# A change to a kernel

A Trainium2 kernel in raw Bass. Each change is traced through the code before it is run; then its result is given, and at the end why.

## The inputs

From the reference program:

~~~python
D_MODEL = 1024
BATCH = 1
SEQ = 256
DEPTH = 2
N_MIXERS = 2
N_A_LAYERS = (DEPTH + 1) // 2
N_B_LAYERS = DEPTH // 2
EPS = 1e-6
HG_HEADS = 6
HG_KDIM = 128
HG_VDIM = 128
HG_CHUNK = 64
HG_F = HG_HEADS * HG_KDIM
HG_V = HG_HEADS * HG_VDIM
MLA_HEADS = 6
MLA_Q_LORA = 384
MLA_KV_LORA = 256
MLA_NOPE = 128
MLA_ROPE = 64
MLA_QK = MLA_NOPE + MLA_ROPE
MLA_VDIM = 128
ROPE_THETA = 10000.0
Q_BLOCK = 128
MEM_LEN = 256
MEM_HEADS = 4
MEM_HDIM = 64
MEM_W = MEM_HEADS * MEM_HDIM
MIX_W = 768
OUT_W = MIX_W + MEM_W
HG_IN_W = 2 * HG_F + 2 * HG_V + MEM_W
MLA_IN_W = MLA_Q_LORA + MLA_KV_LORA + MLA_ROPE + MEM_W
D_FF = 2816
CONV_W = 3
DEPTH_2 = 1
CHUNK = 64
D_PLE = 256
D_CONV = 512
CONV_WIDTH = 31
N_HEADS_GLA = 4
D_GLA_K = 256
D_GLA_V = 512
HEAD_K = D_GLA_K // N_HEADS_GLA
HEAD_V = D_GLA_V // N_HEADS_GLA
GATE_RANK = 16
GATE_TAU = 16.0
D_MIX = D_CONV + D_GLA_V
D_IN = 2 * D_CONV + 2 * D_GLA_K + 2 * D_GLA_V + GATE_RANK
_drawn_inputs = setup_inputs
def setup_inputs(seed=0):
    out = dict(first_inputs(seed))
    for name, value in second_inputs(seed + 1).items():
        if name != "x":
            out[name + "_2"] = value
    return out
def setup_inputs(seed=0):
    import zlib
    import numpy as np
    out = dict(_drawn_inputs(seed))
    spreads = {}
    factors = {'mix_norm_g': 3.113,
     'mem_norm_g': 8.0,
     'mem_q_norm_g': 8.0,
     'mem_k_norm_g': 8.0,
     'conv_b': 2.706,
     'hg_out_norm_g': 4.366,
     'mla_qa_norm_g': 8.0,
     'mla_kva_norm_g': 8.0,
     'mla_q_norm_g': 8.0,
     'mla_k_norm_g': 8.0,
     'ffn1_norm_2': 3.646,
     'conv_b_2': 17.719,
     'conv_ln_g_2': 128.215,
     'conv_ln_b_2': 200.0,
     'gate_b_2': 5.132,
     'gla_norm_2': 31.392,
     'ffn2_norm_2': 27.147,
     'ple_norm_2': 200.0,
     'ffn_norm_g': 3.608,
     'mix_norm_2': 3.178,
     'gate_w_up_2': 2.836,
     'p_2': 4.297,
     'ple_w_gate_2': 6.14,
     'ple_w_proj_2': 4.305}
    for name, (base, spread) in spreads.items():
        noise = np.random.default_rng([zlib.crc32(name.encode()), seed]).standard_normal(out[name].shape)
        drawn = base * np.exp(spread * noise) if base else spread * noise
        out[name] = __import__('jax').numpy.asarray(drawn.astype(out[name].dtype))
    for name, factor in factors.items():
        out[name] = (out[name] * factor).astype(out[name].dtype)
    return out
~~~

## The kernel

This version passes the check below. Parts that the changes do not touch are left out, as marked.

~~~python
from contextlib import ExitStack
import numpy as np
import concourse.bass as bass
from concourse import mybir
F32 = mybir.dt.float32
F32R = mybir.dt.float32r
BF16 = mybir.dt.bfloat16
I32 = mybir.dt.int32
U8 = mybir.dt.uint8
ALU = mybir.AluOpType
ACT = mybir.ActivationFunctionType
AX = mybir.AxisListType.X
P = 128
S = 256
T = S // P
D = 1024
KT = D // P
EPS = 1e-6
UNIT = 3072
PIECE = UNIT // 3
NC3 = UNIT // KT
SLOTS = 3
D_FF = 2816
CH = D_FF // P
FFN_UNITS = CH + 1
HEADS = 6
HW = HEADS * P
MEM_HEADS, MEM_HD, MEM_W = 4, 64, 256
# ... lines 29 to 35 stand in the diff
U_F = 0
U_MEM0 = 2
U_Q = 4
U_I = 6
# ... lines 40 to 48 left out
U_FFN2 = U_FFN1 + FFN_UNITS
U_IN2 = U_FFN2 + FFN_UNITS
U_OUT2 = U_IN2 + 7
U_FFN3 = U_OUT2 + 3
U_PROJ = U_FFN3 + FFN_UNITS
# ... lines 54 to 72 left out
NM = MX + P
# ... lines 74 to 83 left out
class Count:
    def __init__(self, sem):
        self.sem, self.n, self.turn, self.per = sem, 0, None, 0
    def inc(self, ins):
        ins.then_inc(self.sem, 1)
        self.n += 1
        return self.n
    def at(self, n):
        return n if self.turn is None else self.turn * self.per + n
# ... lines 93 to 97 left out
def build(nc, stream, vectors, masks, x_in, mem_in, pos_in, ple_in, fin_in, out):
    with ExitStack() as ctx:
# ... lines 100 to 102 left out
        def sem(name):
            if name not in sems:
                sems[name] = ctx.enter_context(nc.semaphore(name))
            return sems[name]
        raw = sb("raw", [P, SLOTS, UNIT])
        w_hi = sb("w_hi", [P, SLOTS, UNIT], F32R)
        w_lo = sb("w_lo", [P, SLOTS, UNIT], F32R)
        x = sb("x", [P, T, D])
        h_both = sb("h_both", [P, KT, 2, S], F32R)
        h_hi, h_lo = h_both[:, :, 0, :], h_both[:, :, 1, :]
# ... lines 113 to 117 left out
        msk = sb("msk", [P, NM], U8)
        zero = sb("zero", [P, P], BF16)
        trig = sb("trig", [P, 2, T, HALF])
        small = sb("small", [P, 208])
        mk_flat = sb("mk_sq", [P, T * MEM_W])
        arena = sb("arena", [P, 9984])
        ps = ctx.enter_context(nc.psum_tensor("ps", [P, 8, 512], F32))
        def V(name, i=0, n=1):
            a, w = _cols[name]
            return vec[:, a + i:a + i + n]
# ... lines 128 to 140 left out
        sq_out, rb = A(7168, 4, 512), A(5632, S)
        NORM = small[:, 200:202]
# ... lines 143 to 161 left out
        C_FACTOR, Q_SCALE, K_SCALE = small[:, 160:164], small[:, 164:166], small[:, 166:168]
# ... lines 163 to 176 left out
        ga, gs, glu, cy = A(0, 4, S), A(1024, 4, S), A(2048, 4, S + TAPS - 1), A(3192, 4, S)
        gq, gk, glr = A(4216, 2, S), A(4728, 2, S), A(5240, S)
        gv, gr, la = A(5496, T, 512), A(6520, T, 512), A(7544, T, 256)
# ... lines 180 to 182 left out
        ep, en, ec, qd = [A(512 * i, 2, S) for i in range(4)]
        kd, ke = A(7544, 2, S), mk_sq
        qu, ku = gq, gk
        csq = A(2048, 4, S)
        q7, k7 = A(8056, 2, P), A(8312, 2, P)
        gA = [room(kflat, 512 * i, (4, P)) for i in range(2)]
# ... lines 189 to 196 left out
        rings = [sem(f"raw_loaded{i}") for i in range(SLOTS)]
        s_hi, s_lo, s_used = sem("hi_ready"), sem("lo_ready"), sem("unit_used")
        s_evac, s_chain = sem("unit_evacuated"), sem("dve_chain")
        FFNS = ((U_FFN0, "cw0"), (U_FFN1, "cw1"), (U_FFN2, None), (U_FFN3, None))
        UP0 = (0, CH, None, None)
        FFN_NORM = (1, 3, 4, 6)
# ... lines 203 to 215 left out
            return sem("half_free"), n if r is None else r * 6 + n
        def part_at(r, i, j):
            return parts(r, i, j) + 1
# ... lines 219 to 225 stand in the diff
        PROJ_BANKS = (4, 2, 1, 3)
# ... lines 227 to 240 stand in the diff
        def left(v, m):
            return v.rearrange("p h (b z m) -> p (h b) z m", z=2, m=m)[:, :, 0, :]
        block = ctx.enter_context(nc.Block())
        @block.sync
        def _(sp):
# ... lines 246 to 261 left out
            def turns(a, b):
                with sp.Fori(0, b - a) as i:
                    for s in range(SLOTS):
                        u = a * SLOTS + SLOTS + s
                        sp.wait_ge(s_lo, i * 9 + (3 * (u - SLOTS) + 3))
                        sp.dma_start(raw[:, s, :], stream[bass.ds(i * SLOTS + u, 1)].rearrange("a p n -> p (a n)"))\
                            .then_inc(rings[s], 16)
            def one(u):
                sp.wait_ge(s_lo, (u - SLOTS) * 3 + 3)
                sp.dma_start(raw[:, u % SLOTS, :], stream[SWAPPED.get(u, u)]).then_inc(rings[u % SLOTS], 16)
            at = 1
            for a, b in ((U_UQ // SLOTS, U_UKV // SLOTS + 1), (U_OUT2 // SLOTS, (U_OUT2 + 2) // SLOTS + 1)):
# ... lines 274 to 276 left out
                at = b
# ... lines 278 to 286 left out
        def _(pool):
            pool.memset(zero[:, :], 0.0).then_inc(sem("zero_set"), 1)
            pool.wait_ge(sem("memT_lo_done"), 2)
            pool.memset(A(4608, HEADS * S), 0.0).then_inc(sem("r_zero"), 1)
# ... lines 291 to 296 stand in the diff
        @block.tensor
        def _(pe):
            def pieces(u, end):
                return u * 3 + -(-end // PIECE)
            def three(o, lh, ll, rh, rl, start, stop):
                pe.matmul(o, lh, rh, start=start, stop=False, skip_group_check=True)
                pe.matmul(o, lh, rl, start=False, stop=False, skip_group_check=True)
                return pe.matmul(o, ll, rh, start=False, stop=stop, skip_group_check=True)
            def full(o, l, r, start=True, stop=True):
                return pe.matmul(o, l, r, start=start, stop=stop, skip_group_check=True)
            def rows(u, c0, n, banks, ah, al, kts=KT, width=NC3, col=0, norm=None, part=None):
                s = u % SLOTS
                for k in range(*(part or (0, kts))):
                    r = slice(k * width + c0, k * width + c0 + n)
                    if k == 0 or pieces(u, r.stop) > pieces(u, r.stop - width):
                        pe.wait_ge(s_lo, pieces(u, r.stop))
                    if norm is not None and k == 2:
                        turn_rest(norm)
                    if norm is not None:
                        pe.wait_ge(sem("hT_ready"), KT * norm + k + 1)
# ... lines 317 to 321 left out
            def cols(u, j, o, norm=None):
                s = u % SLOTS
                for k in range(KT):
                    r = slice(k * NC3 + j * P, k * NC3 + j * P + P)
                    if k == 0 or pieces(u, r.stop) > pieces(u, r.stop - NC3):
                        pe.wait_ge(s_lo, pieces(u, r.stop))
                    if norm is not None:
                        pe.wait_ge(sem("hT_ready"), KT * norm + k + 1)
                    m = three(o, w_hi[:, s, r], w_lo[:, s, r], h_hi[:, k, :], h_lo[:, k, :], k == 0, k == KT - 1)
                return m
            def norm(i):
                if i:
                    warm(WARM)
                for k in range(KT):
                    for t in range(T):
                        if k == 0:
                            pe.wait_ge(sem("factors_done"), T * EARLY.index(i) + t + 1)
                        m = full(ps[:, 4 + k // 2, (k % 2) * S + t * P:(k % 2) * S + (t + 1) * P],
                                 x[:, t, k * P:(k + 1) * P], diag[:, t, :])
                    if k % 2:
                        m.then_inc(sem("xT_ready"), 1)
            def kt_major(u, ah, al, ready, banks=(0, 1, 2, 3), norm=None, units=((0, 1, 2), (3, 4, 5), (6, 7)),
                         midway=None):
                def part(k, e, s, n, start, last):
# ... lines 346 to 375 left out
            def turn_rest(i):
                pe.wait_ge(sem("hT_ready"), KT * i + 4)
                turn(i, 2)
                turn(i, 3)
# ... lines 380 to 391 left out
            def spread(i):
                pe.wait_ge(sem("late_factors"), LATE.index(i) + 1)
                for t in range(T):
                    m = full(ps[:, 7, t * P:(t + 1) * P], NORM[:, t:t + 1].to_broadcast([P, P]), ident)
                m.then_inc(sem("rb_ready"), 1)
            def ffn(i):
                U0, n0 = FFNS[i][0], i * CH
# ... lines 399 to 435 left out
                        pe.wait_ge(sem("hT_ready"), KT * FFN_NORM[i] + k + 1)
# ... lines 437 to 572 left out
                        pe.wait_ge(sem("hT_ready"), k + 1)
# ... lines 574 to 669 left out
            def c_transposes(i0, i1):
                for i in range(i0, i1):
                    src = cq[:, :, i * P:(i + 1) * P] if i < 3 else ckv[:, :, (i - 3) * P:(i - 2) * P]
# ... lines 673 to 696 left out
            def head_S(h):
# ... lines 698 to 700 left out
                bank = ps[:, h % 2, :]
# ... lines 702 to 733 left out
            rows(U_UQ, 384, 384, (6, 0), y_hi, y_lo, 3, 768).then_inc(s_used, 1)
# ... lines 735 to 738 left out
            keys_values(2, (7, 1)).then_inc(s_used, 1)
            pe.wait_ge(s_evac, EV[U_UQ])
            head_S(0)
            pe.wait_ge(sem("k_sums"), 2)
            rows(R_UQ1, 0, 384, (6, 5), y_hi, y_lo, 3, 384).then_inc(s_used, 1)
            pe.wait_ge(s_evac, EV[R_UKV])
            head_T(1)
            for i in range(2, HEADS + 1):
# ... lines 747 to 749 left out
                if i == 2:
                    pe.wait_ge(s_evac, EV[R_UQ1])
# ... lines 752 to 769 left out
                    pe.wait_ge(sem("mla_e_done"), HEADS)
                if k == 4:
                    ma_transposes(1)
# ... lines 773 to 787 stand in the diff
                    pe.wait_ge(s_evac, EV[U_IN2 + 2])
                    for t in range(T):
                        m = full(ps[:, 7, t * 256:(t + 1) * 256], glr[:, t * P:(t + 1) * P], V("gup", 0, 256))
                    m.then_inc(sem("gate_ready"), 1)
            def conv(a, b):
                for n in range(a, b):
                    i, tap = PE_TAPS[n]
                    pe.wait_ge(sem("tap_ready"), n + 1)
                    o = ps[:, 5, (3 - i) * S:(4 - i) * S]
                    full(o, tapd[:, n % 7, :], glu[:, i, tap:tap + S], tap == 0,
                         tap == (TAPS if i == 3 else SHARED) - 1).then_inc(sem("tap_used"), 1)
            pe.wait_ge(sem("la_done"), 1)
            for f in range(2):
                for t in range(T):
                    m = full(ps[:, 6, f * S + t * P:f * S + (t + 1) * P], la[:, t, f * P:(f + 1) * P], tri)
            m.then_inc(sem("cum_ready"), 1)
            pe.wait_ge(sem("glu3_ready"), 1)
            def pair_scores(bank, lhs, rhs):
                for par in range(2):
                    r = slice(par * 64, par * 64 + 64)
                    for f in range(2):
                        for t in range(T):
                            tt = slice(t * P, (t + 1) * P)
# ... lines 811 to 836 stand in the diff
                for h in range(G_HEADS):
                    par, f = h % 2, h // 2
                    o, hs = ps[:, 6 + t, h * P:(h + 1) * P], slice(h * P, (h + 1) * P)
                    if t:
# ... lines 841 to 847 stand in the diff
                    for n, pair in enumerate((1, 0)):
                        pe.wait_ge(sem("go_done"), n + 1)
                        for h in (2 * pair, 2 * pair + 1):
                            for t in range(T):
# ... lines 852 to 857 stand in the diff
                        m = full(ps[:, 7, 0:S], ones, cy[:, i, :], i == 0, i == 3)
                    m.then_inc(sem("mean_ready"), 1)
                elif at == 2:
# ... lines 861 to 865 left out
                elif at == 3:
# ... lines 867 to 870 left out
                pe.wait_ge(sem("y_ready"), KT * 2 + at + 1)
# ... lines 872 to 874 left out
            for k in range(2):
                pe.wait_ge(s_lo, pieces(U_PROJ, (k + 1) * D))
# ... lines 877 to 883 left out
            m.then_inc(s_used, 1)
            pe.wait_ge(sem("hT_ready"), KT * 7 + KT)
# ... lines 886 to 890 left out
            for k in range(KT):
                pe.wait_ge(s_lo, pieces(U_GATE + k // 3, (k % 3) * D + D))
# ... lines 893 to 901 left out
        def _(act):
            evac = Count(s_evac)
            def copy(o, i, scale=1.0):
                return act.activation(o, i, ACT.Copy, scale=scale)
# ... lines 906 to 918 left out
            def split(u):
                for p in range(3):
                    hi(None, u, p)
            def unit(u, *moves):
                split(u + 2)
                evac_only(u, *moves)
            def evac_only(u, *moves):
                act.wait_ge(s_used, u + 1)
                for move in moves[:-1]:
                    move()
                evac.inc(moves[-1]())
            def norm_a(i, between=None):
                for b in range(4 if i else 2):
                    t, half = LAST[b] if i else (0, b)
                    r = slice(half * 512, half * 512 + 512)
                    if i:
                        act.wait_ge(sem("x_done"), 4 * (i - 1) + b + 1)
                    elif b == 0:
                        act.wait_ge(sem("x_loaded0"), 16)
                    c = 2 * t + half
                    act.activation(junk[:, t, r], x[:, t, r], ACT.Square, scale=D ** -0.5,
                                   accum_out=small[:, c:c + 1]).then_inc(sem("ss_done"), 1)
                if between:
                    hi(None, between, 2)
            def late_norm(i, gain):
                def square(n):
# ... lines 945 to 947 left out
                    act.activation(sq_out[:, n, :], x[:, t, half * 512:half * 512 + 512], ACT.Square, scale=D ** -0.5,
                                   accum_out=small[:, c:c + 1]).then_inc(sem("ss_done"), 1)
                def high(k):
                    act.wait_ge(sem("xT_ready"), 4 * i + k // 2 + 1)
                    copy(h_hi[:, k, :], ps[:, XT_BANK[k % 4], (k // 4) * S:(k // 4) * S + S], V(gain, k)).then_inc(sem("h_hi_done"), 1)
# ... lines 953 to 955 left out
                    high(k)
                square(2)
                square(3)
# ... lines 959 to 965 stand in the diff
                    if k == 4 and midway:
                        midway()
                    act.wait_ge(sem("xT_ready"), 4 * i + k // 2 + 1)
                    copy(h_hi[:, k, :], ps[:, 4 + k // 2, (k % 2) * S:(k % 2) * S + S], V(gain, k)).then_inc(sem("h_hi_done"), 1)
            def ffn(i):
                (U0, cw), n0 = FFNS[i], i * CH
                def at(r, n, per=3):
                    return n if r is None else r * per + n
                def body(r, j):
                    g = j % 3
                    if cw:
# ... lines 977 to 979 left out
                        if whole(r, i, j):
                            act.wait_ge(sem("up_ready"), at(r, n0 + j + 1))
# ... lines 982 to 984 left out
                        for z in range(2):
                            act.wait_ge(*product_done(r, i, j, z))
                            act.activation(cv[:, g, z * S:(z + 1) * S], tu[:, g, z * S:(z + 1) * S], ACT.Identity,
                                           scale=w(4 * z + 2), bias=w(4 * z + 3)).then_inc(sem("ev_done"), 1)
                        if r is not None or j < CH - 1:
                            hi(r, U0 + j + 2, 1)
                        act.wait_ge(sem("conv_done"), at(r, n0 + j + 1))
                        act.activation(sa[:, g, :], cv[:, g, 0:S], ACT.Silu).then_inc(sem("silu_done"), 1)
                    else:
                        both = whole(r, i, j)
                        if both:
                            act.wait_ge(sem("up_ready"), at(r, n0 + j + 1))
# ... lines 997 to 1002 left out
                        act.activation(sa[:, g, :], tu[:, g, 0:S], ACT.Silu).then_inc(sem("silu_done"), 1)
# ... lines 1004 to 1060 left out
            act.activation(memn[:, 0:4, :].rearrange("p a b -> p (a b)"), mem[:, 0, :], ACT.Square,
                           scale=D ** -0.5, accum_out=small[:, 6:7]).then_inc(sem("mss_done"), 1)
# ... lines 1063 to 1109 left out
            def tok(dst, b, n, a=0, col=0):
                return [lambda t=t: copy(dst[:, t, a:a + n], ps[:, b + t, col:col + n]) for t in range(T)]
            def normed(dst, banks, n):
                return [lambda t=t: copy(dst[:, t, 0:n], ps[:, banks[t], 0:n], NORM[:, t:t + 1]) for t in range(T)]
# ... lines 1114 to 1159 left out
            act.wait_ge(sem("late_factors"), LATE.index(2) + 1)
# ... lines 1161 to 1178 left out
            def query_sums(banks, g, junk_):
                def one(t, h):
                    i, a = q_stat(t, 2 * g + h), h * QK
                    return act.activation(junk_[2 * t + h], ps[:, banks[t], a:a + QK], ACT.Square,
                                          scale=Q_SCALE[:, t:t + 1], accum_out=small[:, i:i + 1])
# ... lines 1184 to 1204 left out
            def head_E(h):
# ... lines 1206 to 1210 left out
                for t, (o, a, b) in enumerate(((p[:, 0, :], 0, P), (v, P, 3 * P))):
                    f = q_factor(t, h)
                    m = act.activation(o, ps[:, h % 2, a:b], ACT.Exp, bias=small[:, 96 + c + t:97 + c + t],
                                       scale=small[:, f:f + 1], accum_out=small[:, 112 + c + t:113 + c + t])
# ... lines 1215 to 1232 left out
            act.wait_ge(s_evac, EV[U_UQ])
            head_T(0)
            hi(None, U_OUT1, 0)
            act.wait_ge(s_used, R_UKV + 1)
            evac.inc(keys_values(2, (7, 1)))
            head_E(0)
            act.wait_ge(s_evac, EV[R_UKV])
            act.wait_ge(s_used, R_UQ1 + 1)
# ... lines 1241 to 1264 left out
            late_norm(3, "ffn1")
            hi(None, U_OUT1 + 4, 1)
            hi(None, U_OUT1 + 4, 2)
            ffn(1)
            late_norm(4, "ffn2")
# ... lines 1270 to 1293 stand in the diff
            act.activation(g_abs, g_abs, ACT.Exp, scale=-1.0).then_inc(sem("ga2"), 1)
            act.wait_ge(sem("ga2"), 1)
            act.activation(g_abs, g_abs, ACT.Ln, bias=1.0).then_inc(sem("g_ln_done"), 1)
            def tap_diags(a, b):
                for n in range(a, b):
                    i, tap = PE_TAPS[n]
                    if n >= 7:
# ... lines 1301 to 1307 stand in the diff
            act.activation(ep, cum, ACT.Exp, scale=1.0 / 16)
# ... lines 1309 to 1329 stand in the diff
                    i = t * G_HEADS + h
# ... lines 1331 to 1343 stand in the diff
            for n, i in enumerate(GLA_ORDER[4:]):
                act.wait_ge(sem("yn_done"), n + 1)
                act.activation(csq[:, i, :], cy[:, i, :], ACT.Silu, scale=V("lng", i), bias=V("lnb", i)).then_inc(sem("cs_done"), 1)
                act.wait_ge(sem("cs_done"), n + 1)
                copy(y_hi[:, i, :], csq[:, i, :]).then_inc(sem("y_hi_done"), 1)
            split(U_OUT2 + 3)
            hi(None, U_OUT2 + 4, 0)
            late_norm(6, "ffn3")
            hi(None, U_OUT2 + 4, 1)
            hi(None, U_OUT2 + 4, 2)
            ffn(3)
            act.wait_ge(sem("pleT_ready"), 1)
            copy(y_hi[:, 3:5, :].rearrange("p a b -> p (a b)"), ps[:, 7, :]).then_inc(sem("ple_hi_done"), 1)
# ... lines 1357 to 1364 left out
            act.wait_ge(sem("late_factors"), LATE.index(7) + 1)
            def end_sigmoid(n):
                t, half = ENDS[n]
                act.wait_ge(sem("gate_sum"), n + 1)
                act.activation(sg[:, t, half * 512:half * 512 + 512], ps[:, GATE_BANKS[2 * t + half], :], ACT.Sigmoid,
                               scale=NORM[:, t:t + 1]).then_inc(sem("sg_done"), 1)
# ... lines 1371 to 1387 left out
        def _(dve):
            chain = Count(s_chain)
# ... lines 1390 to 1392 left out
            def lo(r, u, p):
                if u >= UNITS:
                    return
                n = 3 * u + p + 1
                dve.wait_ge(s_hi, n if r is None else r * 9 + n)
                s = u % SLOTS
                a = extent(u, p) if r is None else slice(p * PIECE, (p + 1) * PIECE)
                dve.tensor_tensor(w_lo[:, s, a], raw[:, s, a], w_hi[:, s, a], ALU.subtract).then_inc(s_lo, 1)
            def split(u):
                for p in range(3):
                    lo(None, u, p)
# ... lines 1404 to 1423 left out
            def norm_a(i, between=None):
# ... lines 1425 to 1441 left out
            def norm_b(i, gain, midway=None):
                for k in range(KT):
                    if k == 4 and midway:
                        midway()
                    dve.wait_ge(sem("h_hi_done"), 8 * i + 2 * (k // 2) + 2)
                    m = dve.scalar_tensor_tensor(h_lo[:, k, :], ps[:, 4 + k // 2, (k % 2) * S:(k % 2) * S + S],
                                                 V(gain, k), h_hi[:, k, :], ALU.mult, ALU.subtract)
                    m.then_inc(sem("hT_ready"), 1)
            def residual(i, u, parts, scale=1.0):
                for n in parts:
                    t, half = LAST[n]
                    r = slice(half * 512, half * 512 + 512)
                    if n < 3:
                        dve.wait_ge(sem("sum_ready"), 3 * i + n + 1)
                    else:
                        dve.wait_ge(s_used, u + 1)
                    dve.scalar_tensor_tensor(x[:, t, r], ps[:, 2 * t + half, :], scale, x[:, t, r],
                                             ALU.mult, ALU.add).then_inc(sem("x_done"), 1)
            def late_norm(i, gain, u, scale=1.0, piece=None):
                for k in range(KT):
                    if k in (0, 2):
                        residual(i - 1, u, (k, k + 1), scale)
                    if k == 0 and piece is not None:
                        lo(None, piece, 0)
                    dve.wait_ge(sem("h_hi_done"), 8 * i + k + 1)
                    m = dve.scalar_tensor_tensor(h_lo[:, k, :], ps[:, XT_BANK[k % 4], (k // 4) * S:(k // 4) * S + S],
                                                 V(gain, k), h_hi[:, k, :], ALU.mult, ALU.subtract)
                    m.then_inc(sem("hT_ready"), 1)
            def late_factors(i):
                dve.wait_ge(sem("ss_done"), 4 * i + 2)
                v = small[:, 192:196].rearrange("p (t h) -> p t h", h=2)
                link(dve.scalar_tensor_tensor(small[:, 196:198], v[:, :, 0], EPS, v[:, :, 1], ALU.add, ALU.add))
                rsqrt(NORM, None, 2, small[:, 196:198], small[:, 198:200], done=sem("late_factors"))
            def ffn(i):
                (U0, cw), n0 = FFNS[i], i * CH
                def at(r, n, per=3):
                    return n if r is None else r * per + n
                def body(r, j):
# ... lines 1480 to 1494 left out
                    if cw:
                        marks = []
                        for tap in (1, 0):
                            for z in range(2):
# ... lines 1499 to 1502 left out
                                if tap:
                                    dve.wait_ge(sem("ev_done"), at(r, 2 * (n0 + j) + z + 1, 6))
                                else:
                                    dve.wait_ge(s_chain, chain.at(marks[z]))
# ... lines 1507 to 1514 left out
                        dve.wait_ge(s_chain, chain.at(marks[2]))
# ... lines 1516 to 1521 left out
                    dve.wait_ge(sem("silu_done"), at(r, n0 + j + 1))
                    if r is None and j == CH - 1:
# ... lines 1524 to 1533 left out
                        lo(None, U0 + j + 2, 2)
                        return
                    dve.tensor_tensor(gg[:, g, :], sa[:, g, :], other, ALU.mult).then_inc(sem("gate_done"), 1)
                    lo(r, U0 + j + 2, 2)
                    dve.wait_ge(sem("g_hi_done"), at(r, n0 + j + 1))
                    dve.tensor_tensor(y_lo[:, g, :], gg[:, g, :], y_hi[:, g, :], ALU.subtract).then_inc(sem("g_lo_done"), 1)
                    lo(r, U0 + j + 3, 0)
# ... lines 1541 to 1547 stand in the diff
                    chain.enter(r, 9 if cw else 0)
                    for j in range(LOOP, LOOP + 3):
                        body(r, j)
# ... lines 1551 to 1559 stand in the diff
            def mem_keys(l):
                src = mk_tok[l]
                dve.wait_ge(s_evac, EV[(U_MEM0, U_MEM1)[l]])
                link(dve.tensor_tensor(mk_sq, src, src, ALU.mult))
                head_sums(mk_sq, 8, MEM_HD)
                rsqrt(*stat(8), scale=1.0 / MEM_HD)
                v = src.rearrange("p t (h w) -> p (t h) w", w=MEM_HD)
                dve.tensor_tensor(v, v, small[:, 72:80].unsqueeze(2).to_broadcast([P, 8, MEM_HD]), ALU.mult).then_inc(sem("mk_done"), 1)
            def ma_queries(l):
# ... lines 1569 to 1573 left out
                dve.tensor_tensor(v, v, small[:, 72:80].unsqueeze(2).to_broadcast([P, 8, MEM_HD]), ALU.mult).then_inc(sem("ma_q_done"), 1)
# ... lines 1575 to 1696 left out
            def place(l):
                m = 1 << l
                for half in range(2):
                    n = 2 * l + half
                    dve.wait_ge(sem("level_ready"), n + 1)
                    if l < LEVELS - 1:
                        dst = hA[:, 6 * half:6 * half + 6, :].rearrange("p a (b z m) -> p a b z m", z=2, m=m)[:, :, :, 1, :]
# ... lines 1704 to 1847 left out
            def head_S(h):
                dve.wait_ge(sem("mla_s_ready"), h + 1)
                c, f = 2 * (h % 2), q_factor(0, h) - h % 2
                bank = ps[:, h % 2, :].rearrange("p (a b) -> p a b", b=P)
# ... lines 1852 to 1875 left out
            for i in range(1, HEADS + 3):
# ... lines 1877 to 1890 left out
                if i == HEADS + 1:
                    lo(None, U_OUT1 + 1, 0)
            ma_maxima(1)
            lo(None, U_OUT1 + 1, 1)
            mem_attention(1)
            late_norm(3, "ffn1", U_OUT1 + 2, 1.0, U_OUT1 + 4)
            late_factors(3)
            lo(None, U_OUT1 + 4, 1)
            lo(None, U_OUT1 + 4, 2)
            ffn(1)
            late_norm(4, "ffn2", U_FFN1 + CH, 1.0, U_FFN2 + 1)
            late_factors(4)
# ... lines 1903 to 1915 stand in the diff
                    w, g_ = V("dw", i * TAPS + tap), glu[:, i, tap:tap + S]
                    if tap == TAPS - 1:
                        m = dve.tensor_scalar(cy[:, i, :], g_, w, V("db", i), ALU.mult, ALU.add)
                    else:
                        dve.wait_ge(s_chain, last[i])
                        m = dve.scalar_tensor_tensor(cy[:, i, :], g_, w, cy[:, i, :], ALU.mult, ALU.add)
                    last[i] = chain.inc(m)
# ... lines 1923 to 1948 stand in the diff
            split(U_IN2 + 6)
            dve.wait_ge(sem("gexp_done"), 1)
            gsc = G_K ** -0.5
            link(dve.scalar_tensor_tensor(qd, gq, gsc, ep, ALU.mult, ALU.mult))
            dve.scalar_tensor_tensor(qu, gq, gsc, en, ALU.mult, ALU.mult)
# ... lines 1954 to 1985 stand in the diff
                for t in range(T):
                    for h in (2 * pair, 2 * pair + 1):
                        i = 72 + t * G_HEADS + h
# ... lines 1989 to 2003 stand in the diff
            split(U_OUT2 + 2)
            dve.wait_ge(sem("var_ready"), 1)
            rsqrt(LN, ps[:, 7, S:S + 2], 2, small[:, 146:148], small[:, 148:150], done=sem("ln_factors"))
            dve.wait_ge(sem("ln_ready"), 1)
            for i in GLA_ORDER[4:]:
                dve.tensor_tensor(cy[:, i, :], cy[:, i, :], ps[:, 5, 0:S], ALU.mult).then_inc(sem("yn_done"), 1)
            for n, i in enumerate(GLA_ORDER[4:]):
                dve.wait_ge(sem("y_hi_done"), 16 + n + 1)
                dve.tensor_tensor(y_lo[:, i, :], csq[:, i, :], y_hi[:, i, :], ALU.subtract).then_inc(sem("y_ready"), 1)
            split(U_OUT2 + 3)
# ... lines 2014 to 2028 left out
            dve.wait_ge(s_evac, EV[U_PROJ])
            def end_sum(n):
# ... lines 2031 to 2033 left out
                dve.tensor_tensor(x[:, t, r], x[:, t, r], proj[:, t, r], ALU.add).then_inc(sem("x_done"), 1)
# ... lines 2035 to 2056 left out
def lay_out(i):
    def grid(w, cols=None):
# ... lines 2059 to 2062 left out
    def unit(*parts):
        flat = [p.reshape(P, -1) for p in parts]
        n = sum(p.shape[1] for p in flat)
        return np.concatenate(flat + [np.zeros((P, UNIT - n), np.float32)], axis=1)
    def model(w, a, b, w2=None, a2=0, b2=0):
        parts = [w[:, a:b]] + ([w2[:, a2:b2]] if w2 is not None else [])
        return unit(grid(np.concatenate(parts, axis=1), NC3))
# ... lines 2070 to 2110 left out
    def conv(layer):
        w, b = i["conv_w"][layer], i["conv_b"][layer]
        g = np.concatenate([w, b[None]], axis=0).reshape(4, 2, CH, P)
        return g.transpose(3, 2, 1, 0).reshape(P, CH * 8)
# ... lines 2115 to 2148 left out
    tok = lambda a: a.reshape(T, P, -1).transpose(1, 0, 2)
# ... lines 2150 to 2168 left out
~~~

## The check

Each version is built for the chip and then run in the instruction-level simulator with its race detector on. The run must end, and the outputs must be finite and agree with the reference within bounds. A version can fail by a data race, a semaphore race, a deadlock, NaN or inf, wrong values, a read of memory that it has not written, or a refusal by the build. The simulator fills memory that was never written with NaN and refuses most reads of bytes that still belong to an earlier tile.

## Change 1, to the kernel above

~~~diff
--- before.py
+++ after.py
@@ -29,7 +29,7 @@
 ROPE, HALF, QK = 64, 32, 192
 G_HEADS, G_K = 4, 64
 TAPS = 31
-SHARED = 13
+SHARED = 6
 CHUNK = 64
 WARM = 16
 LEVELS = 8
@@ -219,7 +219,7 @@
         def sum_at(r, i, j, z):
             n = 2 * parts(None, i, j) + z + 1
             return n if r is None else r * 6 + n
-        LATE, EARLY = (1, 2, 3, 4, 6, 7), (0, 5, 8)
+        LATE, EARLY = (1, 2, 3, 4, 5, 6, 7), (0, 8)
         LAST = ((0, 0), (1, 0), (0, 1), (1, 1))
         XT_BANK = (7, 5, 6, 0)
         GATE_BANKS = (5, 6, 7, 0)
@@ -227,14 +227,16 @@
         ENDS = ((0, 0), (0, 1), (1, 0), (1, 1))
         GLA_UNITS = ((6, 7), (4, 5, 3), (0, 1, 2))
         GLA_ORDER = [k for ks in GLA_UNITS for k in ks]
-        GT_BANK, K7_BANK = (6, 4), (4, 1)
+        GT_BANK, K7_BANK = (6, 4), (4, 6)
         LN = small[:, 144:146]
         YT_BANK = (4, 6, 7)
         HG_UNITS = [U_I, U_I + 1, U_MEM1, U_MEM1 + 1, U_G, U_G + 1]
         IN2_TILES = (U_IN2, U_IN2 + 1, U_IN2 + 3, U_IN2 + 4)
+        TILE_BANKS = ((4, 2), (3, 1), (0, 2), (3, 1))
+        SPREAD = (1, 3, 4, 5, 6)
         PE_TAPS = [(3, tap) for tap in range(TAPS)] + [(2, tap) for tap in range(SHARED)]
         PLAIN = [0, 1, 2, 3, 4, 5] + HG_UNITS + [U_MLA, U_MLA + 1, U_MLA + 2, U_UQ, U_UQ + 1, U_UKV] + \
-                list(range(U_IN2, U_IN2 + 7)) + [U_PROJ]
+                [U_IN2, U_IN2 + 1, U_IN2 + 2, U_IN2 + 3, U_IN2 + 5, U_IN2 + 6, U_PROJ]
         EV = {u: i + 1 for i, u in enumerate(PLAIN)}
         def right(v, m):
             return v.rearrange("p h (b z m) -> p (h b) z m", z=2, m=m)[:, :, 1, :]
@@ -291,6 +293,10 @@
             pool.wait_ge(sem("hg_o_ready"), T)
             pool.wait_ge(sem("ma_qT_ready"), 1)
             pool.dma_start(x[:, :, :], x_in).then_inc(sem("x_back"), 16)
+            pool.wait_ge(sem("late_factors"), LATE.index(3) + 1)
+            for par in range(2):
+                m = pool.memset(gA[par][CHUNK:P, :, 0:CHUNK], 0.0)
+            m.then_inc(sem("gA_clear"), 1)
             pool.wait_ge(sem("late_factors"), LATE.index(6) + 1)
             pool.dma_start(ple, ple_in).then_inc(sem("ple_loaded"), 16)
             pool.dma_start(fin, fin_in).then_inc(sem("fin_loaded"), 16)
@@ -773,15 +779,29 @@
             kt_major(U_OUT1, y_hi, y_lo, beside_heads, norm=3, midway=midway)
             ffn(1)
             ffn(2)
-            norm(5)
             for n, u in enumerate(IN2_TILES):
-                if n >= 2:
-                    pe.wait_ge(s_evac, EV[IN2_TILES[n - 2]])
-                for j in range(3):
-                    m = cols(u, j, ps[:, (n % 2) * 2 + j // 2, (j % 2) * S:(j % 2) * S + S],
-                             5 if n == j == 0 else None)
+                a, b = TILE_BANKS[n]
+                spots = [ps[:, a, 0:S], ps[:, a, S:2 * S], ps[:, b, 0:S]]
+                if n == 0:
+                    for k in range(KT):
+                        pe.wait_ge(s_lo, pieces(u, (k + 1) * NC3))
+                        if k == 2:
+                            turn_rest(5)
+                        pe.wait_ge(sem("hT_ready"), KT * 5 + k + 1)
+                        for j in range(3):
+                            r = slice(k * NC3 + j * P, k * NC3 + j * P + P)
+                            m = three(spots[j], w_hi[:, u % SLOTS, r], w_lo[:, u % SLOTS, r],
+                                      h_hi[:, k, :], h_lo[:, k, :], k == 0 and j != 1, k == KT - 1)
+                else:
+                    if n >= 2:
+                        pe.wait_ge(sem("in2_scaled"), n - 1)
+                    for j in range(3):
+                        m = cols(u, j, spots[j])
                 m.then_inc(s_used, 1)
+                if n == 0:
+                    spread(5)
                 if n == 1:
+                    pe.wait_ge(sem("in2_scaled"), 1)
                     rows(U_IN2 + 2, 0, 256, (4, 5), h_hi, h_lo)
                     cols(U_IN2 + 2, 2, ps[:, 6, 0:S]).then_inc(s_used, 1)
                 if n == 2:
@@ -811,26 +831,28 @@
                             m = full(ps[:, bank + par, (2 * f + t) * P:(2 * f + t + 1) * P],
                                      lhs[r, f, tt], rhs[r, f, tt])
                 return m
-            conv(0, 7)
-            pe.wait_ge(s_evac, EV[IN2_TILES[2]])
-            rows(U_IN2 + 5, 0, 384, (0, 1), h_hi, h_lo).then_inc(s_used, 1)
-            conv(7, 14)
+            pe.wait_ge(sem("in2_scaled"), 3)
+            rows(U_IN2 + 5, 0, 384, (0, 2), h_hi, h_lo).then_inc(s_used, 1)
+            conv(0, 3)
             pe.wait_ge(s_evac, EV[U_IN2 + 5])
+            pe.wait_ge(sem("in2_scaled"), 4)
             pe.wait_ge(sem("gla_in_done"), 1)
             pair_scores(0, kd, qd).then_inc(sem("g_s_ready"), 1)
             pair_scores(6, ku, qu).then_inc(sem("g_s_ready"), 1)
-            pe.wait_ge(s_evac, EV[IN2_TILES[3]])
-            rows(U_IN2 + 6, 0, 384, (2, 3), h_hi, h_lo).then_inc(s_used, 1)
-            conv(14, 21)
-            pe.wait_ge(s_evac, EV[U_IN2 + 6])
             pair_scores(2, ke, qd).then_inc(sem("g_s_ready"), 1)
+            conv(3, 7)
             pe.wait_ge(sem("gA_low"), 1)
+            rows(U_IN2 + 6, 0, 384, (0, 1), h_hi, h_lo, part=(0, 2))
+            pe.wait_ge(sem("gA_same"), 2)
+            pe.wait_ge(sem("k7_done"), 1)
             for par in range(2):
                 r = slice(par * 64, par * 64 + 64)
                 for f in range(2):
                     m = full(ps[:, K7_BANK[par], f * P:(f + 1) * P], k7[r, f, :], q7[r, f, :])
             m.then_inc(sem("g_s_ready"), 1)
-            conv(21, 28)
+            rows(U_IN2 + 6, 0, 384, (0, 1), h_hi, h_lo, part=(2, KT)).then_inc(s_used, 1)
+            conv(7, 13)
+            pe.wait_ge(s_evac, EV[U_IN2 + 6])
             pe.wait_ge(sem("gA_done"), 1)
             pe.wait_ge(sem("gO_done"), 1)
             for t in range(T):
@@ -841,7 +863,7 @@
                         full(o, gO[par][:, f, :], gv[:, 0, hs], True, False)
                     m = full(o, gA[par][:, 2 * f + t, :], gv[:, t, hs], t == 0, True)
                 m.then_inc(sem("g_o_ready"), 1)
-            conv(28, len(PE_TAPS))
+            conv(13, 26)
             def gla_y(k):
                 at = GLA_ORDER.index(k)
                 if at == 0:
@@ -852,6 +874,7 @@
                                 m = pe.transpose(ps[:, GT_BANK[pair], (h % 2) * S + t * P:(h % 2) * S + (t + 1) * P],
                                                  go[:, t, h * P:(h + 1) * P], ident)
                         m.then_inc(sem("yT_ready"), 1)
+                    conv(26, len(PE_TAPS))
                 elif at == 1:
                     pe.wait_ge(sem("cy_done"), 1)
                     for i in range(4):
@@ -959,7 +982,7 @@
                 for k in range(4, KT):
                     high(k)
             def spread(i):
-                act.wait_ge(sem("rb_ready"), FFN_NORM.index(i) + 1)
+                act.wait_ge(sem("rb_ready"), SPREAD.index(i) + 1)
                 copy(rb, ps[:, 7, 0:S]).then_inc(sem("rb_done"), 1)
             def norm_b(i, gain, midway=None):
                 for k in range(KT):
@@ -1270,24 +1293,24 @@
             hi(None, U_FFN2 + 1, 1)
             hi(None, U_FFN2 + 1, 2)
             ffn(2)
-            norm_a(5)
-            norm_b(5, "mix2")
+            late_norm(5, "mix2")
             hi(None, U_IN2 + 1, 1)
             hi(None, U_IN2 + 1, 2)
-            spots = [(ga, 0), (gs, 0), (ga, 1), (gs, 1), (ga, 2), (gs, 2), (ga, 3), (gs, 3),
-                     (gq, 0), (gq, 1), (gk, 0), (gk, 1)]
-            def spots_of(n):
-                def spot(j):
-                    dst, i = spots[3 * n + j]
-                    return act.activation(dst[:, i, :], ps[:, (n % 2) * 2 + j // 2, (j % 2) * S:(j % 2) * S + S],
-                                          ACT.Sigmoid if dst is gs else ACT.Copy)
-                return [lambda j=j: spot(j) for j in range(3)]
-            unit(U_IN2, *spots_of(0))
-            unit(U_IN2 + 1, *spots_of(1))
+            spread(5)
+            def sigmoids(n, *blocks):
+                act.wait_ge(sem("in2_scaled"), n + 1)
+                return [lambda i=i: act.activation(gs[:, i, :], gs[:, i, :], ACT.Sigmoid) for i in blocks]
+            split(U_IN2 + 2)
+            evac_only(U_IN2, *sigmoids(0, 0))
+            split(U_IN2 + 3)
+            evac_only(U_IN2 + 1, *sigmoids(1, 1, 2))
+            act.wait_ge(sem("late_factors"), LATE.index(5) + 1)
             unit(U_IN2 + 2,
-                 *[lambda t=t: act.activation(gr[:, t, 256:512], ps[:, 4 + t, 0:256], ACT.Silu) for t in range(T)],
+                 *[lambda t=t: act.activation(gr[:, t, 256:512], ps[:, 4 + t, 0:256], ACT.Silu, scale=NORM[:, t:t + 1])
+                   for t in range(T)],
                  lambda: copy(glr, ps[:, 6, 0:S]))
-            unit(U_IN2 + 3, *spots_of(2))
+            split(U_IN2 + 5)
+            evac_only(U_IN2 + 3, *sigmoids(2, 3))
             act.wait_ge(sem("gl_done"), 1)
             act.activation(g_abs, la, ACT.Abs).then_inc(sem("ga1"), 1)
             act.wait_ge(sem("ga1"), 1)
@@ -1301,7 +1324,7 @@
                         act.wait_ge(sem("tap_used"), n - 6)
                     copy(tapd[:, n % 7, :], ident, V("dw", i * TAPS + tap)).then_inc(sem("tap_ready"), 1)
             tap_diags(0, 7)
-            unit(U_IN2 + 4, *spots_of(3))
+            split(U_IN2 + 6)
             act.wait_ge(sem("cum_ready"), 1)
             copy(cum[:, :, :].rearrange("p a b -> p (a b)"), ps[:, 6, :]).then_inc(sem("cum_copied"), 1)
             act.wait_ge(sem("cum_copied"), 1)
@@ -1309,21 +1332,26 @@
             act.activation(en, cum, ACT.Exp, scale=-1.0 / 16).then_inc(sem("gexp_done"), 1)
             act.wait_ge(sem("ec_in_done"), 1)
             act.activation(ec, ec, ACT.Exp, scale=1.0 / 16).then_inc(sem("gexp_done"), 1)
-            tap_diags(7, 14)
-            unit(U_IN2 + 5, *tok(gv, 0, 384))
-            tap_diags(14, 21)
+            unit(U_IN2 + 5, *normed(gv, (0, 2), 384))
+            tap_diags(7, 10)
             act.wait_ge(sem("g_s_ready"), 1)
+            act.wait_ge(sem("gA_clear"), 1)
             for par in range(2):
-                m = copy(gA[par], ps[:, par, :].rearrange("p (a b) -> p a b", b=P))
+                low = ps[:, par, :].rearrange("p (a b) -> p a b", b=P)
+                copy(gA[par][0:CHUNK, :, :], low[0:CHUNK, :, :])
+                m = copy(gA[par][CHUNK:P, :, CHUNK:P], low[CHUNK:P, :, CHUNK:P])
             m.then_inc(sem("gA_low"), 1)
-            unit(U_IN2 + 6, *tok(gv, 2, P, 384),
-                 *[lambda t=t: act.activation(gr[:, t, 0:256], ps[:, 2 + t, P:384], ACT.Silu) for t in range(T)])
-            tap_diags(21, 28)
+            split(U_IN2 + 8)
             act.wait_ge(sem("g_s_ready"), 4)
             for par in range(2):
                 m = copy(gO[par], ps[:, K7_BANK[par], 0:S].rearrange("p (a b) -> p a b", b=P))
             m.then_inc(sem("gO_done"), 1)
-            tap_diags(28, 35)
+            tap_diags(10, 14)
+            evac_only(U_IN2 + 6,
+                      *[lambda t=t: copy(gv[:, t, 384:512], ps[:, t, 0:P], NORM[:, t:t + 1]) for t in range(T)],
+                      *[lambda t=t: act.activation(gr[:, t, 0:256], ps[:, t, P:384], ACT.Silu, scale=NORM[:, t:t + 1])
+                        for t in range(T)])
+            tap_diags(14, 20)
             for t in range(T):
                 act.wait_ge(sem("g_o_ready"), t + 1)
                 for h in range(G_HEADS):
@@ -1331,13 +1359,14 @@
                     m = act.activation(gosq[:, i, :], ps[:, 6 + t, h * P:(h + 1) * P], ACT.Square,
                                        accum_out=small[:, 174 + i:175 + i])
             m.then_inc(sem("go_squares"), 1)
-            tap_diags(35, len(PE_TAPS))
-            split(U_OUT2 + 2)
+            tap_diags(20, 33)
             for n, pair in enumerate((1, 0)):
                 act.wait_ge(sem("yT_ready"), 3 + n + 1)
                 for h in (2 * pair, 2 * pair + 1):
                     copy(y_hi[:, 4 + h, :], ps[:, GT_BANK[pair], (h % 2) * S:(h % 2) * S + S], V("glan", h))\
                         .then_inc(sem("y_hi_done"), 1)
+            tap_diags(33, len(PE_TAPS))
+            split(U_OUT2 + 2)
             for i in range(4):
                 act.wait_ge(sem("yc_done"), i + 1)
                 act.activation(csq[:, i, :], cy[:, i, :], ACT.Square).then_inc(sem("ysq_done"), 1)
@@ -1541,7 +1570,7 @@
                     if r is None and j == CH - 2:
                         lo(None, U0 + j + 3, 1)
                 lo(None, U0 + 2, 0)
-                dve.wait_ge(sem("rb_done"), i + 1)
+                dve.wait_ge(sem("rb_done"), SPREAD.index(FFN_NORM[i]) + 1)
                 for j in range(LOOP):
                     body(None, j)
                 with dve.Fori(0, LOOPS) as r:
@@ -1551,9 +1580,6 @@
                     chain.leave(LOOPS)
                 for j in range(LOOP + 3 * LOOPS, CH):
                     body(None, j)
-                if i == 2:
-                    residual(4, U0 + CH, range(4), 0.5)
-                    lo(None, U0 + CH + 2, 0)
             def head_sums(sq, groups, w):
                 v = sq.rearrange("p t (h w) -> p (t h) w", w=w)
                 link(dve.tensor_reduce(small[:, 0:groups], v, AX, ALU.add))
@@ -1903,13 +1929,14 @@
             lo(None, U_FFN2 + 1, 1)
             lo(None, U_FFN2 + 1, 2)
             ffn(2)
-            norm_a(5)
-            norm_b(5, "mix2")
+            late_norm(5, "mix2", U_FFN2 + CH, 0.5, U_IN2 + 1)
+            late_factors(5)
             lo(None, U_IN2 + 1, 1)
             lo(None, U_IN2 + 1, 2)
             link(dve.memset(glu[:, :, 0:TAPS - 1], 0.0))
             pad = TAPS - 1
             taps = [(i, tap) for tap in range(TAPS - 1, -1, -1) for i in range(3) if (i, tap) not in PE_TAPS]
+            taps.sort(key=lambda it: it[0] > 0 or it[1] < TAPS - 4)
             done, last = [0], {}
             def conv(n):
                 for i, tap in taps[done[0]:done[0] + n]:
@@ -1923,26 +1950,44 @@
                 done[0] += n
             def gated(i):
                 return dve.tensor_tensor(glu[:, i, pad:pad + S], ga[:, i, :], gs[:, i, :], ALU.mult)
+            spots = [(ga, 0), (gs, 0), (ga, 1), (gs, 1), (ga, 2), (gs, 2), (ga, 3), (gs, 3),
+                     (gq, 0), (gq, 1), (gk, 0), (gk, 1)]
+            def scaled(n):
+                dve.wait_ge(s_used, IN2_TILES[n] + 1)
+                a, b = TILE_BANKS[n]
+                for j, src in enumerate((ps[:, a, 0:S], ps[:, a, S:2 * S], ps[:, b, 0:S])):
+                    dst, i = spots[3 * n + j]
+                    m = dve.tensor_tensor(dst[:, i, :], src, rb, ALU.mult)
+                return m.then_inc(sem("in2_scaled"), 1)
             split(U_IN2 + 2)
+            dve.wait_ge(sem("rb_done"), SPREAD.index(5) + 1)
+            scaled(0)
+            split(U_IN2 + 3)
             dve.wait_ge(s_evac, EV[U_IN2])
             gated(0)
-            split(U_IN2 + 3)
+            scaled(1)
+            conv(4)
+            split(U_IN2 + 4)
             dve.wait_ge(s_evac, EV[U_IN2 + 1])
             gated(1)
             link(gated(2))
-            conv(9)
-            split(U_IN2 + 4)
-            conv(19)
+            conv(22)
+            dve.wait_ge(sem("gate_ready"), 1)
+            for t in range(T):
+                m = dve.scalar_tensor_tensor(la[:, t, :], ps[:, 7, t * 256:(t + 1) * 256], NORM[:, t:t + 1],
+                                             V("gb", 0, 256), ALU.mult, ALU.add)
+            m.then_inc(sem("gl_done"), 1)
+            scaled(2)
             split(U_IN2 + 5)
             dve.wait_ge(s_evac, EV[U_IN2 + 3])
             gated(3).then_inc(sem("glu3_ready"), 1)
-            dve.wait_ge(sem("gate_ready"), 1)
-            dve.tensor_tensor(la, ps[:, 7, :].rearrange("p (a b) -> p a b", b=256),
-                                  V("gb", 0, 256).unsqueeze(1).to_broadcast([P, T, 256]), ALU.add).then_inc(sem("gl_done"), 1)
-            conv(11)
+            conv(3)
             dve.wait_ge(sem("g_ln_done"), 1)
             dve.scalar_tensor_tensor(la, la, 0.0, g_abs, ALU.min, ALU.subtract).then_inc(sem("la_done"), 1)
-            conv(13)
+            conv(3)
+            scaled(3)
+            dve.wait_ge(sem("in2_scaled"), 4)
+            conv(7)
             dve.wait_ge(sem("cum_copied"), 1)
             c8, e8 = [v.rearrange("p f (c s) -> p (f c) s", s=CHUNK) for v in (cum, ec)]
             dve.tensor_tensor(e8, c8[:, :, CHUNK - 1:CHUNK].to_broadcast([P, 8, CHUNK]), c8, ALU.subtract).then_inc(sem("ec_in_done"), 1)
@@ -1954,32 +1999,28 @@
             dve.tensor_tensor(kd, gk, en, ALU.mult)
             dve.wait_ge(sem("gexp_done"), 2)
             link(dve.tensor_tensor(ke, gk, ec, ALU.mult))
-            dve.tensor_tensor(ku, gk, ep, ALU.mult)
+            dve.tensor_tensor(ku, gk, ep, ALU.mult).then_inc(sem("gla_in_done"), 1)
             for f in range(2):
                 dve.tensor_scalar(k7[:, f, 0:CHUNK], ke[:, f, 0:CHUNK], ep[:, f, 127:128], None, ALU.mult)
                 dve.tensor_copy(k7[:, f, CHUNK:P], ke[:, f, CHUNK:P])
                 dve.tensor_copy(q7[:, f, 0:CHUNK], qd[:, f, P:P + CHUNK])
                 m = dve.tensor_scalar(q7[:, f, CHUNK:P], qd[:, f, P + CHUNK:S], ep[:, f, 191:192], None, ALU.mult)
-            m.then_inc(sem("gla_in_done"), 1)
+            m.then_inc(sem("k7_done"), 1)
             split(U_IN2 + 7)
-            conv(8)
-            split(U_IN2 + 8)
-            def three_d(b, n=4):
-                return ps[:, b, 0:n * P].rearrange("p (a b) -> p a b", b=P)
+            conv(2)
             dve.wait_ge(sem("gA_low"), 1)
             for n, (mask, bank) in enumerate(((MU, 6), (MX, 2))):
-                if n:
-                    conv(6)
-                    dve.wait_ge(s_chain, chain.at(low))
                 dve.wait_ge(sem("g_s_ready"), n + 2)
                 for par in range(2):
-                    low = chain.inc(dve.copy_predicated(gA[par], msk[:, mask:mask + P].unsqueeze(1).to_broadcast([P, 4, P]),
-                                                        three_d(bank + par)))
-            dve.wait_ge(s_chain, chain.at(chain.n))
-            for par in range(2):
-                m = dve.memset(gA[par][CHUNK:P, :, 0:CHUNK], 0.0)
+                    if n:
+                        dve.wait_ge(sem("gA_same"), 2)
+                    m = dve.copy_predicated(gA[par], msk[:, mask:mask + P].unsqueeze(1).to_broadcast([P, 4, P]),
+                                            ps[:, bank + par, :].rearrange("p (a b) -> p a b", b=P))
+                    if n == 0:
+                        m.then_inc(sem("gA_same"), 1)
             m.then_inc(sem("gA_done"), 1)
-            conv(len(taps) - done[0])
+            split(U_IN2 + 8)
+            conv(25)
             dve.wait_ge(sem("go_squares"), 1)
             rsqrt(small[:, 72:80], small[:, 174:182], 8, small[:, 24:32], small[:, 48:56], scale=1.0 / P)
             for pair in (1, 0):
@@ -1989,15 +2030,15 @@
                         m = dve.scalar_tensor_tensor(go[:, t, h * P:(h + 1) * P], ps[:, 6 + t, h * P:(h + 1) * P],
                                                      small[:, i:i + 1], gr[:, t, h * P:(h + 1) * P], ALU.mult, ALU.mult)
                 m.then_inc(sem("go_done"), 1)
-            dve.wait_ge(sem("tap_used"), len(PE_TAPS))
-            dve.tensor_scalar(cy[:, 3, :], ps[:, 5, 0:S], V("db", 3), None, ALU.add)
-            dve.wait_ge(s_chain, last[2])
-            chain.inc(dve.tensor_tensor(cy[:, 2, :], ps[:, 5, S:2 * S], cy[:, 2, :], ALU.add))
-            dve.wait_ge(s_chain, chain.at(chain.n))
-            dve.tensor_copy(small[:, 140:141], small[:, 72:73]).then_inc(sem("cy_done"), 1)
+            conv(4)
             for n, pair in enumerate((1, 0)):
                 for h in (2 * pair, 2 * pair + 1):
                     y_lo_from(4 + h, GT_BANK[pair], (h % 2) * S, V("glan", h), 12 + 2 * n + 2)
+            conv(len(taps) - done[0])
+            dve.wait_ge(sem("tap_used"), len(PE_TAPS))
+            chain.inc(dve.tensor_scalar(cy[:, 3, :], ps[:, 5, 0:S], V("db", 3), None, ALU.add))
+            dve.wait_ge(s_chain, chain.at(chain.n))
+            dve.tensor_tensor(cy[:, 2, :], ps[:, 5, S:2 * S], cy[:, 2, :], ALU.add).then_inc(sem("cy_done"), 1)
             dve.wait_ge(sem("mean_ready"), 1)
             for i in range(4):
                 dve.tensor_tensor(cy[:, i, :], cy[:, i, :], ps[:, 7, 0:S], ALU.subtract).then_inc(sem("yc_done"), 1)
~~~

### Trace

1. The diff, in order.
 - `SHARED` 13 to 6: `PE_TAPS` has 31+6=37 entries.
 - Norm 5 moves from `EARLY` to `LATE`; `K7_BANK` (4,6); `TILE_BANKS`, `SPREAD` are new; `U_IN2+4` leaves `PLAIN`.
 - Pool zeroes the lower-left quadrant of `gA`, sem `gA_clear`.
 - PE: the IN2 tiles move to new banks with sem `in2_scaled`; spread(5) writes bank 7; score, `k7` and conv steps are reordered; `gA_same`, `k7_done` appear.
 - Act: late_norm(5), spread(5), in-place sigmoids on `gs`, NORM scales, `gA` copied in two pieces, tap diagonals regrouped.
 - DVE: residual(4) moves into late_norm(5); `scaled(n)` writes ga/gs/gq/gk; taps re-sorted; gating, conv and mask copies reordered.

2. Indices. late_factors for norm 5 waits value `LATE.index(5)+1`=5; norms 6 and 7 wait 6 and 7. `EARLY.index(8)`=1. rb counts for 1,3,4,5,6 are 1..5, and DVE ffn waits 1,2,3,5. `ss_done` before late_factors(i) totals 2+4i, which is the awaited `4 * i + 2`. `U_FFN2+CH+2` is `U_IN2+1`, so the moved `lo` piece is the same one. How the left-out ffn tail issues the first turns of norm 5 does not show.

3. Does tile 0 disturb the residual sums? Those lie in banks 0..3. Tile 0 writes banks 4 and 2 after hT_ready 41; DVE emits that only after `residual(i - 1, u, (k, k + 1), scale)` at k=0, which reads banks 0 and 2. Tile 1 takes banks 3 and 1 after hT_ready 48, past the residual at k=2. Spread(5) writes bank 7 after all eight h pieces were read. These are ordered.

4. The interleaved accumulation in bank 4: j=0 starts at k=0, j=1 never starts. The Trainium skill's PSUM page says a starting matmul clears the written-bits of the whole bank, so the first product of j=1 overwrites. `k == 0 and j != 1` gives that. Bank 2 has its own start at j=2.

5. Bank reuse. Tile 2 (0,2) waits in2_scaled 1; tile 3 (3,1) waits 2; rows of U_IN2+2 (4,5) wait 1. Rows of U_IN2+5 (0,2) wait 3. Score pairs in 0/1, 6/7 and 2/3 come after EV[U_IN2+5], in2_scaled 4 and gla_in_done. Rows of U_IN2+6 (0,1) follow gA_low. The k7 product into banks 4 and 6 follows `gA_same` 2, so DVE has left bank 6. Each prior reader is covered.

6. Does `gv` overwrite `rb`? `rb` is 5632..5888 and gv's first row is 5496..6008, so they overlap. Act writes gv after `ec_in_done`; DVE raises that after `dve.wait_ge(sem("in2_scaled"), 4)`, thus after the last rb read. Closed. The `ep`/`en` writes over `ga` come after la_done, which is later than gated(3).

7. Deadlock over taps. Act's diagonal 9 needs tap_used 3, which conv(0,3) supplies. Diagonal 13 needs 7 from conv(3,7), diagonal 19 needs 13 from conv(7,13). Diagonal 32 needs 26 from conv(13,26), whose own diagonals 20..25 need at most 19. Diagonal 36 needs 30, and conv(26,37) can reach 33 beforehand. The yT products come before that conv. No cycle. The DVE/act chain at IN2 also moves: scaled(0), sigmoid 0, EV, gated(0), scaled(1), sigmoids 1 and 2, EV.

8. gs and ga through `in2_scaled`: gated(0) reads `ga[0]`, a DVE write. EV[U_IN2] is raised after Act waited in2_scaled 1, so that read is transitively ordered. gated(1), (2) and (3) have the same cover through 2, 2 and 3.

9. The zero quadrant. Pool clears it after late_factors(3), and Act copies only `[0:CHUNK]` and `[CHUNK:P, CHUNK:P]` after `gA_clear`. Whether MU or MX is set there, and whether kflat is written during the two ffns, lies in left-out lines. No fault is shown.

10. The DVE convolution. The sort key is False only for i=0 with tap >= 27, so the first four entries are (0,30), (0,29), (0,28), (0,27). `conv(4)` therefore needs only `glu[:, 0, :]`, and the right data exists in program order. The printed order is:
 `gated(0)`
 `scaled(1)`
 `conv(4)`
 gated(0) writes `glu[:, 0, 30:286]` and raises nothing. The first conv item has tap 30 == TAPS-1 and goes to `dve.tensor_scalar(cy[:, i, :], g_, w, ...)` without a wait; it reads `glu[:, 0, 30:286]`, exactly those bytes.

11. Is there a wait between them that proves gated(0) complete? scaled(1) waits `s_used` for tile 1, which PE raises from in2-independent work; PE never waits on gated(0). `in2_scaled` 2 is raised by scaled(1), but DVE does not wait for it before conv. The second tap waits `last[0]`, after the first read has already been issued. The earlier `link` is on the memset, before gated(0). The removed order had `link(gated(2))` before every conv; the new code keeps that link only before `conv(22)`.

12. Does the queue alone order it? The Trainium skill's VectorE page says the DRAIN does not make a same-engine read-after-write safe and that a semaphore is wanted, though one intervening op removed the measured staleness. Three multiplies intervene here, so values would likely be right; the detector asks for an order. The kernel itself waits for such pairs at a distance: conv waits `last[i]` with other blocks between, the removed mask code waited `low` after conv(6), and new code waits in2_scaled 4 before conv(7).

13. Remaining DVE places: ke and qd are linked before k7/q7; the mask copies wait gA_same; the final cy[2] add waits the whole chain. The tap total 4+22+3+3+7+2+25+4 is 70 of 87, with 17 taken by the last call.

14. Weighing: bank moves, counts and tap rings close. The one open pair is gated(0) against the first tap of `conv(4)`, present on every schedule as an unordered read after write. It is met as a race report before any value is compared. The doubt left is whether the detector demands a wait across intervening ops of one engine, and the unseen masks.

Verdict before the run: it fails with a data race (chance of passing: 36 in 100).

### Result

The version failed with a data race.

~~~text
RaceCondition: Single-core race (core 0)
READ(arena) without proper synchronization with prior op WRITE(arena) which is DVE instruction #1373, but this READ is only synchronized with DVE instructions through #1369.
Prior Instruction I-10628 : DVE TensorTensor wait:S[unit_evacuated]>=19 out=[dt.float32@arena_set+2078:[[9984, 128], [1, 256]]] in=[dt.float32@arena_set:[[9984, 128], [1, 256]], dt.float32@arena_set+1024:[[9984, 128], [1, 256]]] op=AluOpType.mult 
Current Instruction I-10633 : DVE TensorScalarPtr out=[dt.float32@arena_set+3192:[[9984, 128], [1, 256]]] in=[dt.float32@arena_set+2078:[[9984, 128], [1, 256]], dt.float32@vec_set+490:[[1786, 128], [1, 1]], dt.float32@vec_set+584:[[1786, 128], [1, 1]]] op0=AluOpType.mult reverse0=False op1=AluOpType.add reverse1=False apply_transpose=False is_tensor_scalar_addr=False is_scalar_tensor_tensor=False is_tensor_tensor_scan=False negate_second_output=False  update:S[dve_chain]++1
~~~

## Trying a fix

Steps 10 and 11 found it: I-10628 is `gated(0)`, writing glu at arena+2078; I-10633 is the first tap of `conv(4)`, reading it with DVE work known complete only through #1369, not #1373. A counted `s_chain` wait after `scaled(1)` supplies the order and keeps the overlap.

~~~diff
--- before.py
+++ after.py
@@ -1965,6 +1965,7 @@
             split(U_IN2 + 3)
             dve.wait_ge(s_evac, EV[U_IN2])
-            gated(0)
+            opened = chain.inc(gated(0))
             scaled(1)
+            dve.wait_ge(s_chain, chain.at(opened))
             conv(4)
             split(U_IN2 + 4)
~~~

The wait counts the completion of `gated(0)` before the first tap reads it, and every later `s_chain` target is computed from the same counter, so no count slips. `gated(0)` is issued before the wait, so no cycle arises. `link(gated(2))` covers the other two blocks. What may still show is a later fault that the race hid: the masks over the zeroed quadrant of `gA`, or a left-out overlap in the arena. Chance of passing: 77 in 100.

The patched version passed the check.

The run confirms that the counted wait closes the reported pair and that the check finds no second fault behind it; the patched version was not run on a chip. The patch cures the fault with no more order than needed: `scaled(1)` still issues ahead of the wait, and nothing of the change is given up. The code shows no other place to mend. That `link(gated(2))` covers blocks 1 and 2 rests on the left-out body of `link`. No hunk was tested alone.

## Why change 1 failed

The rule comes from the message: a DVE read must be synchronized with the earlier DVE write of the same bytes, and queue order does not count. In the passing kernel `link(gated(2))` stood before the first `conv(9)` and likely covered the earlier `gated(0)` as well.

On a chip, the Trainium skill's VectorE page says the drain does not make such a read safe, but that one intervening DVE op removed the measured staleness. Three multiplies intervene here, so likely only the checker objects (not run on a chip).

The trace in hindsight. The verdict before the run was right. Steps 10 and 11 decided it, and they hold: they named the unguarded first tap and the lost cover of the link. The recount holds too: 87 DVE taps, 70 before the last call, 17 left; 37 PE taps. The failing run settles the doubt of steps 12 and 14: for these two DVE instructions the detector does demand a wait across the intervening ops. Steps 2 and 9 left the ffn tail and the `MU`/`MX` contents to lines left out; the patched version's pass clears them for the simulator.

To carry over. When DVE work is moved ahead of a linked instruction that used to cover several earlier writes, check that each moved read still has a wait that covers the completion of its producer, be it on the producer or on a later instruction whose completion implies it; intervening ops on the same queue do not satisfy the race detector.
